# A change to a kernel

A Trainium2 kernel in raw Bass. Each change is traced through the code before it is run; then its result is given, and at the end why.

## The inputs

From the reference program:

~~~python
D_MODEL = 1024
BATCH = 1
SEQ = 256
DEPTH = 2
HEAD_DIM = 64
D_RNN = D_MODEL // 2
H_RNN = D_RNN // HEAD_DIM
RNN_BLOCK = D_RNN // H_RNN
CONV_W = 4
RG_C = 8.0
H_FOX = (D_MODEL // 2) // HEAD_DIM
FOX_W = H_FOX * HEAD_DIM
H_SB = D_MODEL // HEAD_DIM
SB_W = H_SB * HEAD_DIM
D_FF = 11 * D_MODEL // 4
Q_BLOCK = 128
RMS_EPS = 1e-6
N_EVEN = (DEPTH + 1) // 2
N_ODD = DEPTH // 2
HY_IN = 2 * D_RNN + 3 * FOX_W + H_FOX
HY_MIX = D_RNN + FOX_W
GRID_W = 64
CTX_LEN = 256
A_HEADS = 8
A_KV_HEADS = 2
A_WINDOW = 128
A_BLOCK = 128
B_HEADS = 8
NA_ROWS = 8
NA_COLS = 16
QA_W = A_HEADS * HEAD_DIM
KVA_W = A_KV_HEADS * HEAD_DIM
QKVB_W = B_HEADS * HEAD_DIM
EVEN_SPLITS = (QA_W, QA_W + KVA_W, QA_W + 2 * KVA_W, QA_W + 2 * KVA_W + QKVB_W, QA_W + 2 * KVA_W + 2 * QKVB_W)
EVEN_IN = QA_W + 2 * KVA_W + 3 * QKVB_W
EVEN_OUT = (A_HEADS + B_HEADS) * HEAD_DIM
C_HEADS = 16
C_Q_RANK = 384
C_KV_RANK = 256
C_NOPE = 64
C_ROPE = 32
C_V = 64
C_IN = C_Q_RANK + C_KV_RANK + C_ROPE
def setup_inputs(seed=0):
    out = dict(first_inputs(seed))
    for name, value in second_inputs(seed + 1).items():
        if name != "x":
            out[name + "_2"] = value
    return out
def setup_inputs(seed=0):
    import zlib
    import numpy as np
    out = dict(_drawn_inputs(seed))
    spreads = {}
    factors = {'rg_conv_b': 2.921,
     'rg_gate_b': 8.0,
     'fox_qk_norm': 4.707,
     'norm_mix_2': 8.0,
     'a_q_norm_2': 8.0,
     'a_k_norm_2': 8.0,
     'a_sink_2': 8.0,
     'b_q_norm_2': 8.0,
     'b_k_norm_2': 8.0,
     'b_rpb_2': 8.0,
     'o_qa_norm_2': 8.0,
     'o_kva_norm_2': 7.807,
     'o_qn_nope_2': 8.0,
     'o_qn_rope_2': 8.0,
     'o_kn_nope_2': 8.0,
     'o_kn_rope_2': 8.0}
    for name, (base, spread) in spreads.items():
        noise = np.random.default_rng([zlib.crc32(name.encode()), seed]).standard_normal(out[name].shape)
        drawn = base * np.exp(spread * noise) if base else spread * noise
        out[name] = jnp.asarray(drawn.astype(out[name].dtype))
    for name, factor in factors.items():
        out[name] = (out[name] * factor).astype(out[name].dtype)
    return out
~~~

## The kernel

This version passes the check below. Parts that the changes do not touch are left out, as marked.

~~~python
from contextlib import ExitStack
import numpy as np
import concourse.bass as bass
from concourse import mybir
ALU = mybir.AluOpType
ACT = mybir.ActivationFunctionType
F32 = mybir.dt.float32
F32R = mybir.dt.float32r
AX_X = mybir.AxisListType.X
P = 128
D = 1024
DC = D // P
T = 256
TJ = 2 * T
# ... lines 15 to 20 left out
EPS = 1e-6
# ... lines 22 to 45 left out
def build(nc, ap):
    with ExitStack() as ctx:
        def sb(name, shape, dt=F32):
            return ctx.enter_context(nc.sbuf_tensor(name, shape, dt))
        def sem(name):
            return ctx.enter_context(nc.semaphore(name))
        x = sb("x_res", [P, DC, TJ])
        hh = sb("h_hi", [P, DC, TJ], F32R)
        hl = sb("h_lo", [P, DC, TJ], F32R)
        raw = [sb(f"raw{i}", [P, SLOT]) for i in range(2)]
        wh = [sb(f"w_hi{i}", [P, SLOT], F32R) for i in range(2)]
        wl = [sb(f"w_lo{i}", [P, SLOT], F32R) for i in range(2)]
        scr = sb("scratch", [P, 4096])
        small = sb("small", [P, 64])
        vecs = sb("vecs", [P, NV])
        base_c = sb("base_c", [P, 2 * P + 2])
        mods = sb("mods", [P, 96, 2])
        gmod = sb("gmod", [P, 6, DC])
        cond_s = sb("cond_silu", [P, DC, 32])
        ada_part = sb("ada_part", [P, T])
        n_blk = sb("norm_blk", [P, 6 * T])
        n_sq = n_blk[:, 0:TJ].rearrange("p (a b) -> p a b", a=2)
        n_acc, n_root, n_inv, n_add = (n_blk[:, k * T:(k + 1) * T] for k in range(2, 6))
        st_small = sb("step_small", [P, 64])
        creg = sb("const_region", [P, 2720])
        ARENA = 4 * 16384
        at = int(nc.sbuf_usable_end) // 64 * 64 - ARENA - 64
        raw_a = nc.alloc_sbuf_tensor_at("raw_ada", [P, SLOT], F32, offset=at - 4 * SLOT)
        ya_hi = nc.alloc_sbuf_tensor_at("y_high", [P, 4, TJ], F32R, offset=at - 4 * SLOT)
        g_both = nc.alloc_sbuf_tensor_at("g_both", [P, 2, 8192], F32R, offset=at)
        gh, gl = g_both[:, 0, :], g_both[:, 1, :]
        arena = nc.alloc_sbuf_tensor_at("arena", [P, 16384], F32, offset=at)
        assert int(nc.sbuf_base) <= at - 4 * SLOT
        psum = ctx.enter_context(nc.psum_tensor("psum", [P, 8, 512], F32))
# ... lines 80 to 94 left out
        cs = Carve(scr)
        s_buf, p_buf, pt_buf = cs(2, 512), cs(3, 512), cs(2, 512)
        row_t = cs(512)
        cs2 = Carve(scr)
        sq_buf, tmp_buf = cs2(2, 512), cs2(4, 256)
        cs5 = Carve(scr)
        ffn_a, ffn_t, ffn_g, ffn_u = cs5(2, 256), cs5(2, 256), cs5(2, 256), cs5(256)
        cs3 = Carve(scr)
        mlp_r, mlp_g = cs3(512), cs3(512)
        cs4 = Carve(scr)
# ... lines 105 to 120 left out
        e_qk, a_v, b_v = ca(13, TJ), ca(4, P), ca(4, 512)
        b_bias = ca(2, 8, T)
        ac0 = ca.n
        w_mask, col_mask = ca(2, T), ca(T)
        ac1 = ca.n
        ya_lo = nc.alloc_sbuf_tensor_at("y_low", [P, 4, TJ], F32R, offset=at + 4 * ca.n)
        assert ca.n + 4 * TJ <= 16384
        cst = Carve(scr)
        st_p, st_pt = cst(4, TJ), cst(4, TJ)
        e_sq = n_blk[:, 0:2 * TJ].rearrange("p (a b) -> p a b", a=2)
        e_row = n_blk[:, 2 * TJ:3 * TJ]
        e_tmp = scr[:, 0:2 * T].rearrange("p (a b) -> p a b", a=2)
        cc = Carve(creg)
        e_sel, e_bsel, cos_a, sin_a, rot_a = cc(13, 32), cc(13, P), cc(T), cc(T), cc(P)
        NCE = cc.n
        cm = Carve(arena)
        m_q, m_k, m_v = cm(16, T), cm(16, TJ), cm(4, 1024)
        cd = Carve(creg)
        m_sel, m_bsel, cos_m, sin_m, rot_m = cd(16, 32), cd(16, MQ), cd(T), cd(T), cd(MR)
        NCM = cd.n
        cl5 = Carve(arena)
        lat_c, lat_kv = cl5(3, T), cl5(2, TJ)
# ... lines 143 to 167 left out
        gemm_done = sem("gemm_done")
        bank_free = sem("bank_free")
# ... lines 170 to 189 left out
        e_bias_ready, e_roped = sem("e_bias_ready"), sem("e_roped")
        st_scored, st_shifted, st_exp = sem("st_scored"), sem("st_shifted"), sem("st_exp")
        st_prob, st_turned, st_turn_in = sem("st_prob"), sem("st_turned"), sem("st_turn_in")
        st_out, st_y = sem("st_out"), sem("st_y")
        stored = sem("stored")
        def wait(eng, s, v):
            if isinstance(v, int) and v <= 0:
                return
            eng.wait_ge(s, v)
# ... lines 199 to 210 left out
        class Pos:
# ... lines 212 to 214 left out
            def n(self, name, by=0):
                self.k[name] = self.k.get(name, 0) + by
                return self.k[name]
        LAST_PANEL = sum(n for _, n, _ in weight_plan()) - 1
        def stick_order():
            for g in range(4):
                for m in range(3):
                    yield "proj", (g, m)
                    if g and m != 1:
                        yield "pair", 2 * (g - 1) + m // 2
            for pairs, i in (((6,), 0), ((7,), 1), ((8, 9), 2), ((10,), 3)):
                for k in pairs:
                    yield "pair", k
                yield "out", i
        def fox_jobs():
            for h in range(8):
                r = slice(64 * (h % 2), 64 * (h % 2) + 64)
                for t in range(2):
                    yield dict(q=f_qk[r, h // 2, t * P:(t + 1) * P], k=f_qk[r, 4 + h // 2, :], L=T,
                               scale=HD ** -0.5, fox=(h, t), sink=None, bias=None,
                               v=[f_v[:, b, h * HD:(h + 1) * HD] for b in range(2)], y=(4 + h // 2, T), h=h, t=t)
        def even_steps():
            steps = []
            for kind in "ab":
                for c in range(4):
                    group = 8 * (kind == "b") + 2 * c
                    for t in range(2):
                        steps.append(dict(kind=kind, c=c, base=0, L=TJ, jobs=[(m, t, 0) for m in range(2)],
# ... lines 243 to 246 left out
        E_STEPS = even_steps()
        def even_order():
            def unit(n):
                yield "a", n
                yield "b", n
            for n in range(8):
                yield from unit(n)
                if n in (1, 2, 3, 4, 5, 7):
# ... lines 255 to 290 stand in the diff
                yield "out", q
        def latent_jobs():
            for h in range(16):
                for t in range(2):
                    yield dict(q=m_q[0:MQ, h, t * P:(t + 1) * P], k=m_k[0:MQ, h, :], L=TJ, scale=MQ ** -0.5,
                               bias=None, fox=None, sink=None,
                               v=[m_v[:, b, h * HD:(h + 1) * HD] for b in range(4)], y=(h // 2, 0), h=h, t=t)
        block = ctx.enter_context(nc.Block())
        @block.sync
        def _(sp):
            sp.dma_start(vecs[:], ap["vecs"]).then_inc(vecs_loaded, 16)
            p, off = 0, 0
            for name, n, width in weight_plan():
                panels = ap["weights"][off:off + n * P * width].rearrange("(n p w) -> n p w", p=P, w=width)
                def load(j, s, base=p, panels=panels, width=width):
                    wait(sp, lo_ready, 2 * (base + j - 1))
# ... lines 307 to 309 left out
                for j in range(first):
# ... lines 311 to 316 left out
                    else:
                        sp.dma_start(x[:, :, T:TJ], ap["x_ctx"]).then_inc(ctx_loaded, 16)
# ... lines 319 to 326 left out
            wait(sp, bank_free, FINAL_UNITS + 2)
# ... lines 328 to 330 left out
        def _(pool):
            def ada_load(k):
                wait(pool, ada_done, k)
# ... lines 334 to 342 left out
            pool.wait_ge(gemm_done, EV["hy_in"])
            pool.dma_start(arena[:, fc0:fc1], ap["fox_c"]).then_inc(phase_loaded[0], 16)
            ada_loads(12, 34)
            pool.wait_ge(gemm_done, EV["sb_in"])
            pool.dma_start(arena[:, sc0:sc1], ap["sb_c"]).then_inc(phase_loaded[1], 16)
            pool.dma_start(creg[:, 0:NCE], ap["even_c"]).then_inc(phase_loaded[2], 16)
            ada_loads(34, ADA_PANELS)
            pool.wait_ge(gemm_done, EV["e_in"])
            pool.dma_start(arena[:, ac0:ac1], ap["even_m"]).then_inc(phase_loaded[2], 16)
            pool.dma_start(b_bias.rearrange("p a b c -> p (a b c)"), ap["rpb"]).then_inc(bias_loaded, 16)
            pool.wait_ge(phase_loaded[2], 32)
            pool.wait_ge(bias_loaded, 16)
            for t in range(2):
                nc.gpsimd.tensor_tensor(b_bias[:, t, :, :], b_bias[:, t, :, :],
                                        col_mask.unsqueeze(1).broadcast_to([P, 8, T]), ALU.add).then_inc(e_bias_ready, 1)
            pool.wait_ge(st_y, 9)
            pool.dma_start(creg[:, 0:NCM], ap["latent_c"]).then_inc(phase_loaded[3], 16)
        @block.scalar
        def _(act):
            pos = Pos()
            def hi(s, turn, e, w, between=None):
                act.wait_ge(raw_loaded[s], 16 * turn)
                wait(act, gemm_done, e)
                for n, a in enumerate((slice(0, w // 2), slice(w // 2, w))):
                    nc.scalar.activation(wh[s][:, a], raw[s][:, a], ACT.Copy).then_inc(hi_ready, 1)
# ... lines 368 to 373 left out
            def square(c):
                n = pos.n("sqn", 1)
                wait(act, n_acc_done, 8 * ((n - 1) // 8) + c - 1)
# ... lines 377 to 380 left out
            def square_pair(c, u):
                act.wait_ge(bank_free, u + 3)
                square(c)
                square(c + 1)
            def square_root():
                act.wait_ge(n_summed, pos.n("root", 1))
# ... lines 387 to 406 left out
            def swiglu(i, j):
                n = pos.n("unit") + 2 * i + j
                act.wait_ge(scaled_a, n + 1)
                nc.scalar.activation(ffn_t[:, j, :], ffn_a[:, j, :], ACT.Tanh, scale=0.5).then_inc(tanh_done, 1)
                act.wait_ge(bank_free, pos.u + 2 * i + j + 3)
                nc.scalar.activation(flat(gh, (2 * i + j) * T, T), ffn_g[:, j, :], ACT.Copy).then_inc(g_hi_done, 1)
            def ffn(f, lead):
                stage(11, 2, 1, 2, swiglu, peel=1, lead=lead)
                pos.n("unit", 22)
# ... lines 416 to 428 left out
            def softmax_jobs(jobs):
                base = pos.n("jobs")
                for k in range(len(jobs) + 2):
                    if k < len(jobs):
# ... lines 433 to 435 left out
                        wait(act, turn_done, j - 2)
# ... lines 437 to 443 left out
                    if k >= 2:
# ... lines 445 to 447 left out
                        wait(act, pv_done, j - 1)
                        nc.scalar.activation(pt_buf[:, j % 2, 0:L], psum[:, 4 + j % 2, 0:L],
                                             ACT.Copy).then_inc(turn_in, 1)
                pos.n("jobs", len(jobs))
            def stick_pair(k):
# ... lines 453 to 455 left out
                        nc.scalar.activation(sb_e[:, h % 2, :], sb_e[:, h % 2, :], ACT.Exp, scale=-1.0).then_inc(sb_e_done, 1)
                    for h in (2 * k, 2 * k + 1):
                        act.wait_ge(sb_e_done, 4 * k + 1 + h % 2)
                        nc.scalar.activation(sb_e[:, h % 2, :], sb_e[:, h % 2, :], ACT.Ln, bias=1.0).then_inc(sb_e_done, 1)
                if 1 <= k <= 8:
                    wait(act, sb_o_done, k - 2)
                    for h in (2 * k - 2, 2 * k - 1):
# ... lines 463 to 474 stand in the diff
                    act.wait_ge(st_shifted, k + 1)
                    if s["kind"] == "a":
                        nc.scalar.activation(st_small[:, 32 + z:32 + z + nj], st_small[:, 24 + z:24 + z + nj], ACT.Exp)
                    for n, (m, t, col) in enumerate(s["jobs"]):
# ... lines 479 to 484 stand in the diff
                for what, k in even_order():
                    if what == "a":
                        if k % 2 == 0:
                            hi_next(0, 0, 1, pos.e, SLOT)
                            pos.p += 1
                        unit_of[k] = pos.u
                        pos.u += 1
                        pos.e += 1
                    elif what == "sum":
                        act.wait_ge(bank_free, unit_of[k + (k >= 5)] + 3)
                        wait(act, e_sq_used, sums - 1)
                        nc.scalar.activation(e_sq[:, sums % 2, :], e_qk[:, k, :], ACT.Square).then_inc(e_sq_made, 1)
                        sums += 1
                    elif what == "root":
# ... lines 499 to 502 left out
                    elif what in ("spread", "rope"):
                        pos.u += 1
                        pos.e += 1
                    elif what == "slot":
                        step_slot(k)
                    elif what == "out":
# ... lines 509 to 520 left out
            for f in range(4):
# ... lines 522 to 546 left out
                elif f == 2:
                    for what, k in stick_order():
# ... lines 549 to 552 left out
                        elif what == "out":
# ... lines 554 to 558 left out
            norm(TJ)
            even()
            norm(TJ)
# ... lines 562 to 564 left out
            norm(TJ)
# ... lines 566 to 568 left out
            norm(TJ)
# ... lines 570 to 576 left out
            for h in range(1, 16):
                nc.scalar.activation(m_k[64:96, h, :], m_k[64:96, 0, :], ACT.Copy).then_inc(krope_done, 1)
# ... lines 579 to 584 left out
        def _(dve):
# ... lines 586 to 623 left out
            def freed(u):
                dve.wait_ge(bank_free, u + 3)
            def swiglu_evac():
# ... lines 627 to 631 left out
                def evac(i, j):
# ... lines 633 to 638 left out
                    dve.wait_ge(gemm_done, pos.e + 2 * i + j + 1)
# ... lines 640 to 649 left out
                    V.tensor_tensor(ffn_g[:, j, :], ffn_u[:], psum[:, bank, T:2 * T], ALU.mult).then_inc(bank_free, 1)
# ... lines 651 to 683 left out
            def inverse_norm():
                dve.wait_ge(n_rooted, pos.n("root", 1))
                V.reciprocal(n_inv, n_root).then_inc(n_inv_done, 1)
                dve.wait_ge(n_inv_done, pos.n("root"))
# ... lines 688 to 691 left out
            def ffn_out(f, gain):
                for q in range(16):
# ... lines 694 to 696 left out
                    if q % 2:
                        c = q // 2
                        dve.wait_ge(gemm_done, pos.e + q + 1)
                        V.scalar_tensor_tensor(n_add, psum[:, (pos.u + c) % 2, 0:T], 0.25, n_inv, ALU.mult,
                                               ALU.mult).then_inc(bank_free, 1)
# ... lines 702 to 716 left out
            def pair_out(k, u, gain):
                xs = x[:, 2 * k:2 * k + 2, 0:T]
                V.tensor_tensor(xs, psum[:, u % 2, :].rearrange("p (a b) -> p a b", a=2), xs, ALU.add).then_inc(bank_free, 1)
# ... lines 720 to 730 left out
            def squares(parts):
                for src in parts:
                    q = pos.n("sq")
                    wait(dve, sq_used, q - 1)
# ... lines 735 to 744 left out
            def root(rows, n, factor, eps=EPS):
# ... lines 746 to 781 left out
            def softmax_jobs(jobs):
                base = pos.n("jobs")
                for k in range(len(jobs) + 4):
                    if k < len(jobs):
# ... lines 786 to 789 left out
                        wait(dve, exp_done, j - 1)
                        if job["fox"]:
                            h, t = job["fox"]
                            kk = do(V.scalar_tensor_tensor(sb_, f_mask[:, t, :], ci[:, t, h:h + 1], cj[:, h, :],
# ... lines 794 to 835 left out
            def evac_copies(copies, e, by=None):
                dve.wait_ge(gemm_done, e)
                for n, (dst, src) in enumerate(copies):
                    ins = V.tensor_copy(dst, src) if by is None else V.tensor_tensor(dst, src, by, ALU.mult)
                    if n == len(copies) - 1:
                        ins.then_inc(bank_free, 1)
# ... lines 842 to 851 left out
            V.memset(small[:, 60:61], 0.0).then_inc(bank_free, 1)
            V.memset(small[:, 61:62], 0.0).then_inc(bank_free, 1)
# ... lines 854 to 877 left out
            def hybrid():
# ... lines 879 to 961 left out
                for k in range(4):
                    lo_next(k, 0, 1)
                    dve.wait_ge(gemm_done, pos.e + k + 1)
# ... lines 965 to 968 left out
            def stick_pair(k):
                if k < 8:
                    wait(dve, sb_w_done, 2 * k - 2)
# ... lines 972 to 987 left out
                if k >= 3:
# ... lines 989 to 992 left out
                    V.tensor_tensor(hl[:, c, T:TJ], o, hh[:, c, T:TJ].bitcast(F32), ALU.subtract).then_inc(sb_y, 1)
            def stick():
                halves = lambda b: psum[:, b, :].rearrange("p (a b) -> p a b", a=2)
                def out_slice(i):
                    lo_next(0, 0, 1)
                    pos.p += 1
                    for m in range(4):
                        dve.wait_ge(gemm_done, pos.e + m + 1)
# ... lines 1001 to 1019 left out
            def derive(layer, which, name, who, slot):
                c0 = 48 * layer + 8 * (1 + 3 * which)
                g = vecs[:, VOFF[name] + 8 * layer:VOFF[name] + 8 * layer + 8]
                step(V.scalar_tensor_tensor(gmod[:, slot, :], mods[:, c0:c0 + 8, who], 1.0, g, ALU.add, ALU.mult))
# ... lines 1024 to 1030 left out
            def gated_unit(c, bank, e, u, layer, what, joint):
                dve.wait_ge(gemm_done, e)
# ... lines 1033 to 1039 left out
                ins.then_inc(bank_free, 1)
                freed(u)
            def step_shift(k):
                s, z = E_STEPS[k], 4 * (k % 2)
# ... lines 1044 to 1046 left out
                src = psum[:, 2:4, 0:TJ]
# ... lines 1048 to 1061 left out
            def step_weigh(k):
                s, z = E_STEPS[k], 4 * (k % 2)
                nj = len(s["jobs"])
                tot, rec, es = (st_small[:, o + z:o + z + nj] for o in (16, 24, 40))
                dve.wait_ge(st_exp, sum(len(v["jobs"]) for v in E_STEPS[0:k + 1]))
                if s["kind"] == "a":
                    step(V.tensor_tensor(tot, tot, es, ALU.add))
                step(V.reciprocal(rec, tot))
                for n, (m, t, col) in enumerate(s["jobs"]):
                    p = st_p[:, 2 * (k % 2) + m, col:col + s["L"]]
                    ins = V.tensor_scalar(p, p, rec[:, n:n + 1], None, ALU.mult)
                ins.then_inc(st_prob, 1)
            def step_read(k):
                s = E_STEPS[k]
                if s["last"]:
                    g = s["group"]
                    o = psum[:, 6 + (g % 2 if g >= 8 else 0), 0:T]
                    cols = slice(s["base"], s["base"] + T)
                    y_hi, y_lo = ((ya_hi, ya_lo) if g < 8 else (hh, hl))
                    dve.wait_ge(st_out, k + 1)
                    step(V.tensor_copy(y_hi[:, s["c"], cols], o))
                    V.tensor_tensor(y_lo[:, s["c"], cols], o, y_hi[:, s["c"], cols].bitcast(F32),
                                    ALU.subtract).then_inc(st_y, 1)
            def even():
# ... lines 1086 to 1090 left out
                def place(n):
                    b = n % 2
                    if n <= 4:
                        return lambda s: (e_qk[:, n, :], psum[:, s, :])
                    if n == 5:
                        return lambda s: (a_v[:, :, :], psum[:, s, :].rearrange("p (a b) -> p a b", a=4))
                    if n <= 13:
                        return lambda s: (e_qk[:, n - 1, :], psum[:, s, :])
# ... lines 1099 to 1101 left out
                for what, k in even_order():
# ... lines 1103 to 1106 left out
                    elif what == "b":
                        evac_copies([place(k)(pos.u % 2)], pos.e + 1)
                    elif what == "root":
                        rows = (10, 16)[k]
                        dve.wait_ge(e_rooted, k + 1)
                        V.reciprocal(e_row[0:rows, :], e_row[0:rows, :]).then_inc(e_row_done, 1)
                    elif what == "spread":
                        dve.wait_ge(gemm_done, pos.e + 1)
                        V.scalar_tensor_tensor(e_qk[:, k, :], e_qk[:, k, :], gains[k], psum[:, pos.u % 2, :], ALU.mult,
                                               ALU.mult).then_inc(bank_free, 1)
                        freed(pos.u)
                        pos.u += 1
                        pos.e += 1
                    elif what == "rope":
                        dve.wait_ge(gemm_done, pos.e + 1)
                        V.tensor_tensor(e_tmp[:, k % 2, :], psum[:, pos.u % 2, 0:T], sin_a[:], ALU.mult).then_inc(bank_free, 1)
                        freed(pos.u)
                        step(V.tensor_tensor(e_qk[:, k, 0:T], e_qk[:, k, 0:T], cos_a[:], ALU.mult))
                        V.tensor_tensor(e_qk[:, k, 0:T], e_qk[:, k, 0:T], e_tmp[:, k % 2, :], ALU.add).then_inc(e_roped, 1)
                        dve.wait_ge(e_roped, (k + 1) % 5 + 1)
# ... lines 1127 to 1138 stand in the diff
                            pos.p += 1
                        gated_unit(k % 8, pos.u % 2, pos.e + 1, pos.u, 0, 2, True)
                        pos.u += 1
                        pos.e += 1
            def relu2(bank, e, u, dst, fs, gn):
                dve.wait_ge(gemm_done, e)
                V.tensor_scalar(mlp_r[:], psum[:, bank, :], 0.0, None, ALU.max).then_inc(bank_free, 1)
# ... lines 1146 to 1166 left out
            def mlp_latent():
# ... lines 1168 to 1174 left out
                def evac_out(i, j):
                    if j % 2:
                        k = 2 * i + j // 2
                        bank = (pos.u + j // 2) % 2
                        dve.wait_ge(gemm_done, pos.e + 4 * i + j + 1)
# ... lines 1180 to 1183 left out
                        wide_seq(V.scalar_tensor_tensor(xs, psum[:, bank, T:TJ], g, xs, ALU.mult, ALU.add), k)
                        V.scalar_tensor_tensor(xs, psum[:, bank, 0:T], g, xs, ALU.mult, ALU.add).then_inc(bank_free, 1)
                        freed(pos.u + k)
                stage(4, 4, 1, 2, evac_out, last=True)
            def latent():
# ... lines 1189 to 1207 left out
                head_norms([m_k[0:MQ, 0, :]] + [m_k[0:HD, h, :] for h in range(1, 16)], 32, TJ,
# ... lines 1209 to 1226 left out
                def evac(i, j):
                    u = pos.u + 2 * i + j
                    dve.wait_ge(gemm_done, pos.e + 2 * i + j + 1)
# ... lines 1230 to 1238 left out
                    ins.then_inc(bank_free, 1)
# ... lines 1240 to 1249 left out
            dve.wait_ge(bank_free, pos.u + 2)
# ... lines 1251 to 1261 left out
        def _(pe):
# ... lines 1263 to 1266 left out
            def product(out, pairs):
                for n, (sh, sl, mh, ml) in enumerate(pairs):
                    mm(out, sh, mh, start=n == 0, stop=False)
                    mm(out, sh, ml, start=False, stop=False)
                    ins = mm(out, sl, mh, start=False, stop=n == len(pairs) - 1)
                return ins
# ... lines 1273 to 1276 left out
            def bank(u):
                pe.wait_ge(bank_free, u + 1)
# ... lines 1279 to 1286 left out
            def wtile(s, k, c, width):
                a = k * width + c * P
                return wh[s][:, a:a + P], wl[s][:, a:a + P]
# ... lines 1290 to 1295 left out
            def first_chunks(out, s):
                for m in range(2):
                    for k in range(DC):
                        if m == 0:
                            pe.wait_ge(h_ready, pos.n("h", 1))
                        w_hi, w_lo = wtile(s, k, m, 2 * P)
# ... lines 1302 to 1315 left out
            def ffn(f):
                ab = pos.n("ada", 11) - 11
                def into(i, j, s):
                    bank(pos.u + 2 * i + j)
                    chunks = first_chunks if isinstance(i, int) and i == 0 and j == 0 else two_chunks
                    chunks(psum[:, (pos.u + j) % 2, :], s).then_inc(gemm_done, 1)
# ... lines 1322 to 1330 left out
                def out_of(i, j, s):
                    half = j % 2
# ... lines 1333 to 1343 left out
                    ins.then_inc(gemm_done, 1)
# ... lines 1345 to 1350 left out
            def ada(k):
                pe.wait_ge(ada_loaded, 16 * k + 16)
                wait(pe, ada_copied, k)
# ... lines 1354 to 1358 left out
            def ada_sum(k):
                pe.wait_ge(ada_copied, k + 1)
                wait(pe, ada_in, k)
# ... lines 1362 to 1365 left out
            def sums(tables, n, rows, last_rows=None):
                u = pos.n("su", 1)
                wait(pe, small_free, u - 6)
# ... lines 1369 to 1376 left out
            def small_out():
                u = pos.n("su", 1)
                wait(pe, small_free, u - 6)
# ... lines 1380 to 1389 left out
            def softmax_jobs(jobs):
                base = pos.n("jobs")
                for k in range(len(jobs) + 3):
                    if k < len(jobs):
                        j, job = base + k, jobs[k]
                        wait(pe, exp_done, j - 1)
                        mm(psum[:, 2 + j % 2, 0:job["L"]], job["q"], job["k"], start=True,
                           stop=True).then_inc(score_done, 1)
                    if 2 <= k <= len(jobs) + 1:
                        j, job = base + k - 2, jobs[k - 2]
                        pe.wait_ge(prob_ready, j + 1)
                        wait(pe, turn_in, j - 1)
# ... lines 1402 to 1405 left out
                    if k >= 3:
                        j, job = base + k - 3, jobs[k - 3]
                        pe.wait_ge(turn_in, j + 1)
                        if j % 4 == 0:
                            wait(pe, y_ready, j // 4 - 1)
# ... lines 1411 to 1418 left out
            def unit():
                bank(pos.u)
                b = pos.u % 2
                pos.u += 1
                pos.e += 1
                return psum[:, b, :]
# ... lines 1425 to 1428 left out
            def chunk_unit(s, m, width, n, kc=DC, src=(hh, hl), k0=0, col=None):
                a0 = m * P if col is None else col
                out = unit()
                product(out[:, 0:n], [(wh[s][:, k * width + a0:k * width + a0 + P],
                                       wl[s][:, k * width + a0:k * width + a0 + P],
                                       hh[:, k0 + k, 0:n], hl[:, k0 + k, 0:n]) for k in range(kc)]).then_inc(gemm_done, 1)
            def token_tiles(s, tiles, col, cols, width):
# ... lines 1436 to 1441 left out
                ins.then_inc(gemm_done, 1)
            def hybrid():
                for k in range(8):
                    s = take()
                    (two_chunks if k else first_chunks)(unit(), s).then_inc(gemm_done, 1)
# ... lines 1447 to 1478 left out
                for k in range(4):
                    s = take()
                    two_chunks(unit(), s, T).then_inc(gemm_done, 1)
            def out_proj():
                def work(i, j, s):
                    bank(pos.u + 2 * i + j)
                    two_chunks(psum[:, (pos.u + j) % 2, :], s).then_inc(gemm_done, 1)
                stage(2, 2, 1, 2, work)
            def stick_pair(k, u0):
                if k < 8:
                    c = k
                    wait(pe, sb_z_in, 2 * k)
                    if k % 2 == 0:
                        pe.wait_ge(bank_free, u0 + 3 * (k // 2 + 1) + 2)
# ... lines 1493 to 1499 left out
                if 1 <= k <= 8:
                    wait(pe, sb_i_in, 2 * k - 2)
# ... lines 1502 to 1509 left out
                if 2 <= k <= 9:
                    c = k - 2
                    pe.wait_ge(sb_w_done, 2 * c + 2)
                    wait(pe, sb_y, c - 1)
# ... lines 1514 to 1522 left out
            def stick():
                u0 = pos.u
                for what, k in stick_order():
                    if what == "proj":
                        s = take()
                        if k[1] < 2:
                            (two_chunks if k != (0, 0) else first_chunks)(unit(), s).then_inc(gemm_done, 1)
# ... lines 1530 to 1535 left out
                    elif what == "out":
                        s = take()
                        pe.wait_ge(sb_y, 2 * k + 2)
                        for m in range(4):
# ... lines 1540 to 1544 left out
                            ins.then_inc(gemm_done, 1)
                    else:
                        stick_pair(k, u0)
            def joint_chunks(i, j, s, per_iter):
                for m in range(2):
                    bank(pos.u + 2 * per_iter * i + 2 * j + m)
                    product(psum[:, (pos.u + m) % 2, :],
                            [(*wtile(s, k, m, 2 * P), hh[:, k, :], hl[:, k, :]) for k in range(DC)]
                            ).then_inc(gemm_done, 1)
            def step_scores(k):
                s = E_STEPS[k]
                c, L, base = s["c"], s["L"], s["base"]
                wait(pe, st_exp, sum(len(v["jobs"]) for v in E_STEPS[0:k]))
                q, key = (c, 4) if s["kind"] == "a" else (5 + c, 9 + c)
                for t in sorted({job[1] for job in s["jobs"]}):
                    for m in range(2):
                        r = slice(64 * m, 64 * m + 64)
                        col = 0 if base == 0 else t * T
                        ins = mm(psum[:, 2 + m, col:col + L], e_qk[r, q, base + t * P:base + (t + 1) * P],
                                 e_qk[r, key, TJ - L:TJ], start=True, stop=base != 0)
# ... lines 1565 to 1569 left out
            def step_turn(k):
                s = E_STEPS[k]
                pe.wait_ge(st_prob, k + 1)
                wait(pe, st_turn_in, 2 * k)
# ... lines 1574 to 1577 left out
                ins.then_inc(st_turned, 1)
            def step_out(k):
                s = E_STEPS[k]
                g, c = s["group"], s["c"]
                pe.wait_ge(st_turn_in, 2 * k + 2)
                if s["first"]:
                    wait(pe, st_y, g if g <= 8 else g - 1)
                bank_ = 6 + (g % 2 if g >= 8 else 0)
                tiles = range(4) if s["base"] == 0 else range(2, 4)
                for t in sorted({job[1] for job in s["jobs"]}):
                    for n, tile in enumerate(tiles):
                        for m in range(2):
# ... lines 1590 to 1592 left out
                            ins = mm(psum[64 * m:64 * m + 64, bank_, t * P:(t + 1) * P], v,
                                     st_pt[:, 2 * (k % 2) + m, at_:at_ + P], start=n == 0, stop=n == len(tiles) - 1)
                ins.then_inc(st_out, 1)
            def even():
                pe.wait_ge(h_ready, pos.n("h"))
                rope_after = {}
                for what, k in even_order():
                    if what in "ab":
                        if what == "a":
                            if k % 2 == 0:
                                s = take()
                            out = unit()
                        h = int(what == "b")
                        if k == 5:
                            for t in ((0, 1), (2, 3))[h]:
                                ins = product(out[:, t * P:(t + 1) * P],
                                              [(hh[:, kk, t * P:(t + 1) * P], hl[:, kk, t * P:(t + 1) * P],
                                                *wtile(s, kk, 1, 2 * P)) for kk in range(DC)])
                        elif k < 14:
                            for kk in range(4 * h, 4 * h + 4):
                                w_hi, w_lo = wtile(s, kk, k % 2, 2 * P)
                                mm(out, w_hi, hh[:, kk, :], start=kk == 0, stop=False)
                                mm(out, w_hi, hl[:, kk, :], start=False, stop=False)
                                ins = mm(out, w_lo, hh[:, kk, :], start=False, stop=kk == DC - 1)
                        else:
                            t = 2 * (k % 2) + h
                            ins = product(out[:, h * T:h * T + T],
                                          [(hh[:, kk, t * P:(t + 1) * P], hl[:, kk, t * P:(t + 1) * P],
                                            wh[s][:, kk * T:kk * T + T], wl[s][:, kk * T:kk * T + T])
                                           for kk in range(DC)])
                        if h:
                            ins.then_inc(gemm_done, 1)
                    elif what == "sum":
# ... lines 1626 to 1633 left out
                    elif what == "spread":
                        rows = 10 if k < 5 else 16
                        pe.wait_ge(e_row_done, 1 + (k >= 5))
                        rope_after[k] = pos.u + 3
                        mm(unit(), e_bsel[0:rows, k, :], e_row[0:rows, :], start=True, stop=True).then_inc(gemm_done, 1)
                    elif what == "rope":
                        pe.wait_ge(bank_free, rope_after[k])
                        out = unit()
                        mm(out[:, 0:T], rot_a[:], e_qk[:, k, 0:T], start=True, stop=True).then_inc(gemm_done, 1)
                    elif what == "slot":
                        if k in (0, 3, 6, 9):
# ... lines 1645 to 1651 stand in the diff
                            step_scores(k)
                        if 1 <= k <= len(E_STEPS):
                            step_turn(k - 1)
                        if 2 <= k <= len(E_STEPS) + 1:
                            step_out(k - 2)
# ... lines 1657 to 1667 stand in the diff
                def out_of(i, j, s):
                    bank(pos.u + 2 * i + j)
                    product(psum[:, (pos.u + j) % 2, :],
                            [(wh[s][:, k * P:(k + 1) * P], wl[s][:, k * P:(k + 1) * P],
                              gh[:, k * TJ:(k + 1) * TJ], gl[:, k * TJ:(k + 1) * TJ]) for k in range(16)]
                            ).then_inc(gemm_done, 1)
                stage(4, 2, 1, 2, out_of)
            def mlp_latent():
                pe.wait_ge(h_ready, pos.n("h"))
                def into(i, j, s):
                    bank(pos.u + 2 * i + j)
                    two_chunks(psum[:, (pos.u + j) % 2, :], s).then_inc(gemm_done, 1)
                stage(8, 2, 1, 2, into)
                pe.wait_ge(g_ready, pos.n("g", 16))
                def out_of(i, j, s):
                    half = j % 2
                    if half == 0:
                        bank(pos.u + 2 * i + j // 2)
                    out = psum[:, (pos.u + j // 2) % 2, :]
                    for k in range(16):
                        a, g0 = k * P, (half * 16 + k) * T
                        first, last = half == 0 and k == 0, half == 1 and k == 15
                        mm(out, wh[s][:, a:a + P], g_both[:, :, g0:g0 + T], start=first, stop=False)
                        ins = mm(out[:, 0:T], wl[s][:, a:a + P], gh[:, g0:g0 + T], start=False, stop=last)
                    ins.then_inc(gemm_done, 1)
                stage(4, 4, 1, 2, out_of)
            def latent():
# ... lines 1695 to 1700 left out
                chunk_unit(s, 1, 2 * P, TJ)
                s = take()
                chunk_unit(s, 0, 160, TJ)
                chunk_unit(s, 0, 160, TJ, col=32)
                norm(T, 3)
                norm(TJ, 2, 2)
                pe.wait_ge(h_ready, pos.n("h"))
                for n in (3, 3, 2):
                    s, width = take(), 2 * n * MQ
                    for m in range(n):
                        out = unit()
                        for r in range(2):
                            a = (2 * m + r) * MQ
                            ins = product(out[0:MQ, r * T:(r + 1) * T],
# ... lines 1715 to 1717 left out
                        ins.then_inc(gemm_done, 1)
                for k in range(2):
                    s = take()
                    for m in range(8):
                        chunk_unit(s, m, D, TJ, kc=2, k0=3)
                    wv = [w[s][:].rearrange("p (k h d) -> p k h d", k=2, d=P) for w in (wh, wl)]
                    for t in range(4):
                        out = unit()
                        product(out[:, :], [(hh[:, 3 + kk, t * P:(t + 1) * P], hl[:, 3 + kk, t * P:(t + 1) * P],
                                             wv[0][:, kk, :, HD:P], wv[1][:, kk, :, HD:P]) for kk in range(2)]
                                ).then_inc(gemm_done, 1)
                pe.wait_ge(phase_loaded[3], 16)
                head_norms([(MQ, T)] * 16, 32, T, lambda c: m_sel[0:MQ, c, :], lambda c, m: m_bsel[0:32, c, 0:m])
                head_norms([(MQ, TJ)] + [(HD, TJ)] * 15, 32, TJ, lambda c: m_sel[0:HD if c else MQ, c, :],
# ... lines 1732 to 1747 left out
            norm(TJ, halves=2)
            even()
            norm(TJ, halves=2)
# ... lines 1751 to 1753 left out
            norm(TJ, halves=2)
# ... lines 1755 to 1777 left out
        ins = []
# ... lines 1779 to 1802 left out
    for half in range(2):
# ... lines 1804 to 1872 left out
        for half in range(2):
# ... lines 1874 to 1938 left out
~~~

## The check

Each version is built for the chip and then run in the instruction-level simulator with its race detector on. The run must end, and the outputs must be finite and agree with the reference within bounds. A version can fail by a data race, a semaphore race, a deadlock, NaN or inf, wrong values, a read of memory that it has not written, or a refusal by the build. The simulator fills memory that was never written with NaN and refuses most reads of bytes that still belong to an earlier tile.

## Change 1, to the kernel above

~~~diff
--- before.py
+++ after.py
@@ -255,36 +255,42 @@
                     yield "sum", n - 1 if n < 6 else n - 2
                 if n == 5:
                     yield "root", 0
-            for c in range(5):
-                yield "spread", c
+            yield "spread", 4
+            yield "spread", 0
             yield from unit(8)
+            yield "rope", 4
             yield "sum", 6
-            yield "rope", 4
             yield "rope", 0
+            yield "spread", 1
+            smalls = {(9, "b"): (("rope", 1), ("spread", 2)), (10, "b"): (("spread", 3), ("rope", 2)),
+                      (11, "b"): (("rope", 3),)}
             k = 0
             for n in range(9, 15):
                 for half in "ab":
-                    yield "slot", k
                     yield half, n
-                    k += 1
                     if half == "a":
                         yield "sum", n - 2
-                        if n == 14:
-                            yield "root", 1
-                    elif n < 12:
-                        yield "rope", n - 8
-            for n in (15, 16):
-                yield from unit(n)
-                for c in range(4):
-                    yield "spread", 5 + 4 * (n - 15) + c
-            yield "slot", k
+                    yield from smalls.get((n, half), ())
+                    yield "slot", k
+                    k += 1
+            yield "root", 1
+            yield from unit(15)
+            yield from unit(16)
+            yield "spread", 5
+            yield "spread", 9
+            yield "slot", 12
             yield "a", 17
-            yield "slot", k + 1
+            yield "slot", 13
             yield "b", 17
+            yield "spread", 6
+            yield "spread", 10
+            later = {14: 7, 15: 11, 17: 8, 18: 12}
             q = 0
-            for k in range(k + 2, len(E_STEPS) + 3):
+            for k in range(14, len(E_STEPS) + 3):
                 yield "slot", k
-                if k not in (18, 21, 24, 25, 26):
+                if k in later:
+                    yield "spread", later[k]
+                if k in (15, 16, 18, 19, 21, 22, 23, 24):
                     yield "out", q
                     q += 1
             for q in range(8, 16):
@@ -463,12 +469,6 @@
                         act.wait_ge(sb_i_in, h + 1)
                         nc.scalar.activation(sb_w[:, h % 4, :], sb_z[:, h % 4, :], ACT.Exp).then_inc(sb_w_done, 1)
             def step_slot(k):
-                if 1 <= k <= len(E_STEPS):
-                    act.wait_ge(st_turned, k)
-                    wait(act, st_out, k - 2)
-                    for m in range(2):
-                        nc.scalar.activation(st_pt[:, 2 * ((k - 1) % 2) + m, :], psum[:, 4 + m, :],
-                                             ACT.Copy).then_inc(st_turn_in, 1)
                 if k < len(E_STEPS):
                     s, z = E_STEPS[k], 8 + 4 * (k % 2)
                     nj = len(s["jobs"])
@@ -479,6 +479,12 @@
                         nc.scalar.activation(st_p[:, 2 * (k % 2) + m, col:col + s["L"]], psum[:, 2 + m, col:col + s["L"]],
                                              ACT.Exp, bias=st_small[:, z + n:z + n + 1],
                                              accum_out=st_small[:, 8 + z + n:9 + z + n]).then_inc(st_exp, 1)
+                if 1 <= k <= len(E_STEPS):
+                    act.wait_ge(st_turned, k)
+                    wait(act, st_out, k - 2)
+                    for m in range(2):
+                        nc.scalar.activation(st_pt[:, 2 * ((k - 1) % 2) + m, :], psum[:, 4 + m, :],
+                                             ACT.Copy).then_inc(st_turn_in, 1)
             def even():
                 sums = 0
                 unit_of = {}
@@ -1127,12 +1133,11 @@
                         pos.u += 1
                         pos.e += 1
                     elif what == "slot":
-                        if 1 <= k <= len(E_STEPS):
-                            step_weigh(k - 1)
+                        if k >= 3:
+                            step_read(k - 3)
                         if k < len(E_STEPS):
                             step_shift(k)
-                        if k >= 3:
-                            step_read(k - 3)
+                            step_weigh(k)
                     elif what == "out":
                         if k % 4 == 0:
                             lo_next(0, 0, 1)
@@ -1645,7 +1650,9 @@
                             pe.wait_ge(e_roped, k // 3 + 2)
                         if k == 12:
                             pe.wait_ge(e_bias_ready, 2)
-                            pe.wait_ge(bank_free, pos.u + 2)
+                        if k in (12, 15, 18, 21):
+                            c = (k - 12) // 3
+                            pe.wait_ge(bank_free, max(rope_after[5 + c], rope_after[9 + c]))
                         if k == 14:
                             pe.wait_ge(bank_free, pos.u + 2)
                         if k < len(E_STEPS):
@@ -1657,11 +1664,18 @@
                     elif what == "out":
                         if k % 4 == 0:
                             s = take()
-                        if k in (0, 8):
-                            pe.wait_ge(st_y, 8 + k)
+                        if k == 0:
+                            pe.wait_ge(st_y, 8)
                         y_hi, y_lo = (ya_hi, ya_lo) if k < 8 else (hh, hl)
-                        product(unit(), [(*wtile(s, kk, k % 4, TJ), y_hi[:, kk, :], y_lo[:, kk, :])
-                                         for kk in range(4)]).then_inc(gemm_done, 1)
+                        out = unit()
+                        for kk in range(4):
+                            if k == 8:
+                                pe.wait_ge(st_y, 8 + 2 * kk + 2)
+                            w_hi, w_lo = wtile(s, kk, k % 4, TJ)
+                            mm(out, w_hi, y_hi[:, kk, :], start=kk == 0, stop=False)
+                            mm(out, w_hi, y_lo[:, kk, :], start=False, stop=False)
+                            ins = mm(out, w_lo, y_hi[:, kk, :], start=False, stop=kk == 3)
+                        ins.then_inc(gemm_done, 1)
             def mlp_joint():
                 stage(4, 2, 2, 4, lambda i, j, s: joint_chunks(i, j, s, 2))
                 pe.wait_ge(g_ready, pos.n("g", 16))
~~~

### Trace

1. The hunks in order.
 - `even_order`: moves spreads, ropes 1..4, root 1, slots and outs. It touches units (banks 0, 1), `e_qk`, `e_row`, `e_tmp`, and `e_bsel` in `creg`.
 - ACT `step_slot`: the exp of step k now precedes the copy of turned step k-1.
 - DVE slot: `step_read(k-3)`, `step_shift(k)`, `step_weigh(k)`. The weighing was one slot later.
 - PE slot: the bank_free wait of slot 12 becomes waits on `rope_after` at 12, 15, 18, 21.
 - PE out: a wait on st_y for each kk at k == 8.

2. Unrolled order. `spread 4`, `spread 0`, unit 8, `rope 4`, `sum 6`, `rope 0`, `spread 1`. Then a9, sum 7, slot 0, b9, rope 1, spread 2, slot 1. Then a10, sum 8, slot 2, b10, spread 3, rope 2, slot 3. Then a11, sum 9, slot 4, b11, rope 3, slot 5. Slots 6..11 follow with units 12..14, then root 1, units 15 and 16, spreads 5 and 9, slot 12, a17, slot 13, b17, spreads 6 and 10, slot 14, spread 7, slot 15, spread 11, out 0, slot 16, out 1, slot 17, spread 8, slot 18, spread 12, out 2. The old exclusion list, which tops out at slot 26, and its eight outs in 14..26 fit 24 steps. The new list also yields eight outs there, so q ends at 8.

3. Do the rope counts still meet? DVE waits `(k + 1) % 5 + 1`: rope 4 gives 1, rope 0 gives 2, rope 3 gives 5. PE waits `k // 3 + 2` at slots 0, 3, 6, 9, that is 2, 3, 4, 5, each produced earlier in DVE order. This closes.

4. Are the `rope_after` keys present? Slot 12 needs 5 and 9, slot 15 needs 6 and 10, slot 18 needs 7 and 11, slot 21 needs 8 and 12. All are yielded before their slot. Each value is that unit's u + 3, which is its evacuation, and DVE performs it before its own slot. Closed.

5. Does the slot pipeline deadlock? At slot 1 PE issues scores(1) after st_exp from step 0, then turn(0) after st_prob 1. ACT exps step 1 before waiting st_turned 1. DVE shifts step 1, then weighs it after that exp. At slot 3 DVE reads step 0's group only if `last`; step 1 is the first last one, read at slot 4 with st_out 2 from PE slot 3. PE's step_out(3) in slot 5 waits for st_y of group 1, read by DVE at the head of slot 5, needing st_out 3 from PE slot 4. No cycle appears. ACT's exp k overwrites the `st_p` pair of step k-2; ACT waited for st_turned k-1 in slot k-1, which covers turn(k-2). Closed.

6. Who else owns the bytes of `st_p`? `e_tmp = scr[:, 0:2 * T]` is scr columns 0..511, halves 0..255 and 256..511. `st_p, st_pt = cst(4, TJ), cst(4, TJ)` comes from a fresh Carve of the same `scr`: two times 2048 fill its 4096 columns, so `st_p[:, 0, :]` is columns 0..511. The two alias exactly. Even steps use `2 * (k % 2) + m`, so step 0 with m = 0 fills `st_p[:, 0, 0:512]`.

7. When is the alias written now? Rope 1 comes after slot 0 and before slot 1. DVE in slot 0 has weighed step 0 and raised st_prob to 1. Rope 1 then runs `V.tensor_tensor(e_tmp[:, k % 2, :], psum[...], sin_a[:], ALU.mult)`, which writes scr 256..511, the second half of step 0's live probabilities. PE's step_turn(0), which reads them, is in slot 1, later than rope 1. In the earlier order rope 1 came after slot 1, so turn(0) preceded the rope matmul whose gemm_done DVE waits for. That order is gone.

8. Could some wait order turn(0) against this write? With the rope as unit u, spread 2 is unit u+1, whose `bank` waits bank_free u+2, meaning unit u-1 is evacuated. The rope's own evacuation is count u+3. In slot 1 scores(1) waits only the st_exp count of step 0. The e_roped wait is for k in (0, 3, 6, 9). Turn(0) waits `st_prob` 1, raised before the rope write, and st_turn_in 0, which is skipped. DVE's rope 1 waits gemm_done of the rope matmul, ahead of turn(0) on PE. Nothing orders PE's read and DVE's write. TensorE and VectorE are independent processors that synchronise only through semaphores (the Trainium skill, "Trainium Architecture — The Big Picture"). This is a data race, and either resolution is harmful: if the write lands first, the probabilities are rope products.

9. The middle trips: rope 2 lies between slots 2 and 3 and writes scr 0..255 while step 2 sits in `st_p[:, 0]`; slot 3 waits e_roped 3, satisfied by rope 1, so rope 2 is not covered. Rope 3 between slots 4 and 5 writes 256..511 over step 4's pair, with no e_roped wait in slot 5. The same race repeats.

10. Does Pool's constant reload still follow every reader of `creg`? Pool runs `pool.wait_ge(st_y, 9)` then `pool.dma_start(creg[:, 0:NCM], ap["latent_c"])`. The ninth st_y is group 8, last at step 13, read by DVE in slot 16. Spread 8 comes after slot 17 and spread 12 after slot 18, and both read `e_bsel[0:rows, k, :]`. `e_sel` takes 13*32 = 416 columns and `e_bsel` the next 1664; the reload starts at 0 and holds m_sel, m_bsel, two tables of 256 and more, so it reaches into e_bsel. No wait holds Pool for those spreads: a second race, with latent constants as a possible spread matrix. The earlier order had every spread before slot 12.

11. The new out waits: k == 8 waits st_y 10, 12, 14, 16 for kk 0..3; groups 8+2c and 9+2c give these counts for chunk c. Later outs follow on PE. Closed.

12. Root 1 rewrites `e_row` after spreads 0..3. ACT's lines for it are left out, but sum 12 follows spread 3 on PE and matmuls complete in program order, so nothing printed speaks against it.

13. Ranking: the scratch alias of rope 1 and turn(0) is met first, unordered on every schedule, and the race detector should report it before outputs are compared. The `creg` reload is a later fault of the same kind. Wrong values would be the consequence, not the first report. The forecast is a data race.

Verdict before the run: it fails with a data race (chance of passing: 3 in 100).

### Result

The version failed with a data race.

~~~text
RaceCondition: Single-core race (core 0)
WRITE(scratch) without proper synchronization with prior op READ(scratch) which is PE instruction #8886, but this WRITE is only synchronized with PE instructions through #8878.
Prior Instruction I-12481 :  PE Matmult out=[dt.float32@psum_set+2304:[[4096, 128], [1, 128]]] in=[dt.float32@base_c_set:[[258, 128], [1, 128]], dt.float32@scratch_set+256:[[4096, 128], [1, 128]]] start_tensor_calc=True stop_tensor_calc=True is_transpose=True tile_size=(128, 128) tile_position=(0, 0) 
Current Instruction I-5295 : DVE TensorTensor wait:S[gemm_done]>=210 out=[dt.float32@scratch_set+256:[[4096, 128], [1, 256]]] in=[dt.float32@psum_set+512:[[4096, 128], [1, 256]], dt.float32@const_region_set+2336:[[2720, 128], [1, 256]]] op=AluOpType.mult  update:S[bank_free]++1
~~~

## Trying a fix

Steps 7 and 8 found this fault. The DVE write of scratch+256 is rope 1's `e_tmp[:, 1, :]`, behind gemm_done 210; the unordered PE read #8886 is the transpose of step 0's `st_p` for slot 1. That write knows PE only through #8878. Step 10's `creg` reload is mended too.

~~~diff
--- before.py
+++ after.py
@@ -271,6 +271,6 @@
                     if half == "a":
                         yield "sum", n - 2
+                    yield "slot", k
                     yield from smalls.get((n, half), ())
-                    yield "slot", k
                     k += 1
             yield "root", 1
@@ -362,5 +362,5 @@
                 nc.gpsimd.tensor_tensor(b_bias[:, t, :, :], b_bias[:, t, :, :],
                                         col_mask.unsqueeze(1).broadcast_to([P, 8, T]), ALU.add).then_inc(e_bias_ready, 1)
-            pool.wait_ge(st_y, 9)
+            pool.wait_ge(st_y, 11)
             pool.dma_start(creg[:, 0:NCM], ap["latent_c"]).then_inc(phase_loaded[3], 16)
         @block.scalar
~~~

Ropes 1, 2 and 3 now follow slots 1, 3 and 5, whose PE turns have read steps 0, 2 and 4, and they still precede the `e_roped` waits of slots 3, 6 and 9. The eleventh `st_y` comes in slot 19, after DVE has evacuated spread 12, so Pool cannot overwrite `e_bsel` early. The risks are a left-out user of `e_row` or scratch that the late spreads meet, and the step count behind 11. Chance of passing: 80 in 100.

The patched version passed the check.

The pass confirms that `rope 1` to `rope 3` behind slots 1, 3 and 5 meet no live half of `st_p`; the patched version was not run on a chip. The patch cures the race and leaves the alias in place, and it gives up the early place of those ropes and of spreads 2 and 3. A separate buffer for `e_tmp` is another cure. Calling the read "step 0's `st_p`" rests on left-out lines. The count 11 also rests on left-out step lines, and no run tested that hunk alone.

## Why change 1 failed

Engines synchronise only through semaphores, as the Trainium skill's architecture page has it, so where one engine reads bytes through one view and another engine then writes them through a second view, some wait must order the write after the last read. Before the change, PE issued turns 0, 2 and 4 ahead of the matmuls of ropes 1, 2 and 3, and DVE's `gemm_done` wait for each rope covered the turn as well. A chip could turn rope products into probabilities, so harm is possible there (not run).

The trace in hindsight. The forecast was right. Steps 6 to 8 decided it: the exact alias, the rope placed before `step_turn`, and no wait between them. One clause of step 8 is false: "either resolution is harmful". If the turn reads first, it gets the right probabilities and the rope still finds its own products; only the write landing first does harm.

The message settles the alias and the missing order for an odd rope. It does not show the race of rope 2. Step 10's reload race (`pool.wait_ge(st_y, 9)` against spreads 8 and 12) was not reported. The patched version waits for 11, which by the slot order comes after both spreads. Step 12 rested on left-out ACT lines; the pass supports it in the simulator only.

To carry over. When a reorder moves an engine's scratch write across another engine's slot, list every view carved from the same bytes, and check which semaphore wait, formerly given by issue order, still covers the last reader. Do the same for a reload whose wait count was chosen for the old order of readers.
